# A change to a kernel

A Trainium2 kernel in raw Bass. Each change is traced through the code before it is run; then its result is given, and at the end why.

## The inputs

From the reference program:

~~~python
D_MODEL = 1024
BATCH = 1
SEQ = 1024
DEPTH = 1
ATT_HEADS = 16
ATT_HEAD_DIM = 64
KV_LATENT = 128
IDX_HEADS = 8
IDX_DIM = 64
TOPK_MAX = 256
Q_BLOCK = 128
REL_BUCKETS = 32
REL_MAX_DIST = 128
SSM_INNER = 2 * D_MODEL
SSM_HEAD_DIM = 64
SSM_HEADS = SSM_INNER // SSM_HEAD_DIM
SSM_GROUPS = 4
SSM_HEADS_PER_GROUP = SSM_HEADS // SSM_GROUPS
SSM_STATE = 128
SSM_CONV = 4
SSM_CHUNK = 128
SSM_XBC = SSM_INNER + 2 * SSM_GROUPS * SSM_STATE
FFN_DIM = 2816
FFN_CONV = 3
EPS = 1e-6
IN_SPLITS = (
    ATT_HEADS * ATT_HEAD_DIM,
    KV_LATENT,
    IDX_HEADS * IDX_DIM,
    IDX_DIM,
    IDX_HEADS,
    SSM_INNER,
    SSM_XBC,
    SSM_HEADS,
    D_MODEL,
    D_MODEL,
)
IN_COLS = sum(IN_SPLITS)
MEM_TOKENS = 256
ROPE_THETA = 10000.0
RMS_EPS = 1e-6
NEG_INF = -1e30
MLA_HEADS = 8
Q_LORA = 256
KV_LORA = 128
MLA_NOPE = 64
MLA_ROPE = 32
MLA_QK = MLA_NOPE + MLA_ROPE
MLA_V = 64
MLA_W = MLA_HEADS * MLA_V
DIFF_HEADS = 4
DIFF_D = 32
DIFF_V = 2 * DIFF_D
MEM_HEADS = 4
def setup_inputs(seed=0):
    out = dict(first_inputs(seed))
    for name, value in second_inputs(seed + 1).items():
        if name != "x":
            out[name + "_2"] = value
    return out
def setup_inputs(seed=0):
    import zlib
    import numpy as np
    out = dict(_drawn_inputs(seed))
    spreads = {}
    factors = {'kv_norm': 5.002,
     'conv_ssm_b': 6.474,
     'conv_ffn_b': 7.479,
     'norm_g_2': 8.0,
     'mla_q_norm_g_2': 8.0,
     'mla_kv_norm_g_2': 8.0,
     'mla_qn_g_2': 8.0,
     'mla_kn_g_2': 8.0,
     'diff_qn_g_2': 8.0,
     'diff_kn_g_2': 8.0,
     'diff_lambda_2': 3.97,
     'diff_subln_g_2': 8.0,
     'mem_norm_g_2': 8.0,
     'mem_qn_g_2': 8.0,
     'mem_kn_g_2': 8.0}
    for name, (base, spread) in spreads.items():
        noise = np.random.default_rng([zlib.crc32(name.encode()), seed]).standard_normal(out[name].shape)
        drawn = base * np.exp(spread * noise) if base else spread * noise
        out[name] = __import__('jax').numpy.asarray(drawn.astype(out[name].dtype))
    for name, factor in factors.items():
        out[name] = (out[name] * factor).astype(out[name].dtype)
    return out
~~~

## The kernel

This version passes the check below. Parts that the changes do not touch are left out, as marked.

~~~python
import math
from contextlib import ExitStack
import numpy as np
import concourse.bass as bass
from concourse import mybir
F32 = mybir.dt.float32
BF16 = mybir.dt.bfloat16
I32 = mybir.dt.int32
F32R = mybir.dt.float32r
ALU = mybir.AluOpType
ACT = mybir.ActivationFunctionType
AX = mybir.AxisListType
P = 128
S = 1024
D = 1024
TT = S // P
KT = D // P
EPS = 1e-6
HEADS, HD = 16, 64
LAT = 128
IDXH = 8
TOPK = 256
INNER = 2048
SSMH = 32
GROUPS = 4
HPG = SSMH // GROUPS
CONV = 4
FFN = 2816
FT = FFN // P
XT = (INNER + 2 * GROUPS * 128) // P
O_Q, O_C, O_QI, O_KI, O_WI, O_Z, O_X, O_DT, O_GA, O_GS = (
    0, 1024, 1152, 1664, 1728, 1736, 3784, 6856, 6888, 7912)
BUCKETS, REL_MAX = 32, 128
MEMT = 256
MLAH, NOPE, ROPE, MQK = 8, 64, 32, 96
DH, DD = 8, 32
MEMH = 4
LAM0 = 0.8 - 0.6 * math.exp(-0.3 * 0)
THETA = 10000.0
BIG = 1e30
LOW, TAKEN, SPLIT = -3e38, -3.4e38, -3.2e38
Kf = 1024
W_SLOTS = 8
EXTRA_SLOTS = (12, 13, 14, 15)
def bucket_table():
    n = np.maximum(255 - np.arange(384), 0)
    exact = BUCKETS // 2
    large = exact + (np.log(np.maximum(n, 1).astype(np.float32) / exact)
                     / math.log(REL_MAX / exact) * (BUCKETS - exact)).astype(np.int32)
    b = np.where(n < exact, n, np.minimum(large, BUCKETS - 1))
    out = (b[None, :] == np.arange(BUCKETS)[:, None]).astype(np.float32)
    out[BUCKETS - 1] -= 1.0
    return out
def hybrid_two_blocks(nc, t):
    ctx = ExitStack()
    with ctx:
        def sb(name, shape, dt=F32):
            return ctx.enter_context(nc.sbuf_tensor(name, shape, dt))
        def sem(name):
            return ctx.enter_context(nc.semaphore(name))
        arena_at = -(-nc.sbuf_base // 32) * 32
        arena = sb("arena", [P, 49 * Kf])
        rounded_tiles = {}
        def rounded(off):
            if off not in rounded_tiles:
                rounded_tiles[off] = nc.alloc_sbuf_tensor_at(f"rounded{off}", [P, Kf], F32R,
                                                             offset=arena_at + int(off * Kf) * 4)
            return rounded_tiles[off][:, :]
        def at(off, *shape):
            o, n = int(off * Kf), int(np.prod(shape))
            v = arena[:, o:o + n]
            if len(shape) == 2:
                v = v.rearrange("p (a b) -> p a b", b=shape[1])
            if len(shape) == 3:
                v = v.rearrange("p (a b c) -> p a b c", b=shape[1], c=shape[2])
            return v
# ... lines 77 to 79 left out
        after = scan[:, 1, :]
        ones = scan[:, 2, :]
        strip = sb("strip", [P, S], BF16)
# ... lines 83 to 87 left out
        dt, adt = dtbuf[:, :, 0, :], dtbuf[:, :, 1, :]
        cosb = dtbuf[:, :, 0, 0:16]
        sinb = dtbuf[:, :, 0, 16:32]
        stat = sb("stat", [P, 256])
        neghalf = sb("neghalf", [P, 1])
        negmax = sb("negmax", [P, 4])
        rsum = sb("rsum", [P, 8])
        rinv = sb("rinv", [P, 8])
        lam = sb("lam", [P, 8])
        head_gain = sb("head_gain", [P, 2])
        r_dtb, r_alog, r_dskip = rows[:, 0:32], rows[:, 32:64], rows[:, 64:96]
        r_qn, r_kn = rows[:, 96:192], rows[:, 192:288]
        r_dqn, r_dkn = rows[:, 288:320], rows[:, 320:352]
        sub_gain, head_pair = rows[:, 352:353], rows[:, 354:356]
        r_mqn, r_mkn = rows[:, 416:480], rows[:, 480:544]
        ROWS = [("dt_bias", r_dtb), ("a_log", r_alog), ("d_skip", r_dskip),
                ("mla_qn_g_2", r_qn), ("mla_kn_g_2", r_kn), ("diff_qn_g_2", r_dqn),
                ("diff_kn_g_2", r_dkn), ("mem_qn_g_2", r_mqn),
                ("mem_kn_g_2", r_mkn)]
        COLS = [("conv_ssm_w", 0, 0, CONV * XT), ("conv_ssm_b", 0, 96, XT), ("norm_mix", 0, 120, KT),
# ... lines 108 to 110 left out
        COL_ROWS = [128, 88, 88, 44]
        N_CONSTS = len(COLS) + 4
        def dram(name, shape):
            return nc.dram_tensor(name, shape, F32, kind="Internal").ap()
# ... lines 115 to 121 left out
        psum = ctx.enter_context(nc.psum_tensor("psum", [P, 8, 512], F32))
# ... lines 123 to 127 left out
        tile_of, before = {}, {}
        def bank(name, n=1):
            b = turn[0] if turn[0] + n <= 8 else 0
            turn[0] = (b + n) % 8
            before[name] = owner[b:b + n]
            used[b] += 1
            owner[b:b + n] = [(b, used[b])] * n
            tile_of[name] = (b, used[b], n)
            return psum_of(name)
        def psum_of(name):
            b, _, n = tile_of[name]
            return psum[:, b, :] if n == 1 else psum[:, b:b + n, :].rearrange("p a b -> p (a b)")
        def full(name):
            return filled[tile_of[name][0]]
        def completed(name):
            return filled[tile_of[name][0]], tile_of[name][1]
        def empty(name):
            return evacuated[tile_of[name][0]]
        def written(name):
            return evacuated[tile_of[name][0]], tile_of[name][1] + 1
        def vacated(name, k=0):
            b, count = before[name][k]
            return evacuated[b], count + 1
# ... lines 151 to 157 left out
        def slot_at(i):
            return 41 + i if i < W_SLOTS else EXTRA_SLOTS[i - W_SLOTS]
# ... lines 160 to 174 left out
        def loaded(name):
            i, count = weights[name]
            return wslot_in[i], count
        def weight_at(name, n):
            base = at(slot_at(weights[name][0]), Kf)
            return base[:, 0:(Kf // n) * n].rearrange("p (a b) -> p a b", b=n)
        def split(name):
            return weights_split, split_order.index(name) + 1
        def parts_at(name, n):
            i = weights[name][0]
            return [rounded(slot_at(s))[:, 0:(Kf // n) * n].rearrange("p (a b) -> p a b", b=n) for s in (i + 1, i)]
        def kp(ap):
            return ap.rearrange("(k p) n -> p k n", p=P)
        w_in = kp(t["w_in"][0])
        w_in2 = kp(t["w_in_2"][0])
        def w_cols(name, w, k0, kn, lo, n, gate=0, split=False):
            weight(name, [(kn, n, 0, n, w[:, k0:k0 + kn, lo:lo + n])], gate, split)
        def w_wide(name, w, kn, lo, n, gate=0, split=False):
            for k in range(0, kn, 2):
                w_cols((name, k), w, k, 2, lo, n, gate, split)
# ... lines 195 to 197 left out
        C_N = LAT + IDXH + SSMH
# ... lines 199 to 233 left out
        for c, (lo, n) in enumerate(IN2):
# ... lines 235 to 252 left out
        exp_ready = sem("exp_ready")
        probs_ready = sem("probs_ready")
# ... lines 255 to 283 left out
        x3_out = sem("x3_out")
        pos_in = sem("pos_in")
        dn_spent = sem("dn_spent")
        angle = sem("angle")
        trig = sem("trig")
        w_small_in = sem("w_small_in")
        heads_ready = sem("heads_ready")
        sq_ready = sem("sq_ready")
        sq_made = sem("sq_made")
        out_done = sem("out_done")
        hT = at(0, KT, S)
        x_tok = at(8, TT, D)
        hs = at(16, 2, D)
        qT = at(8, KT, S)
        attT = qT
        zbuf = at(37.5, 4, 512)
        qiT, kiT = at(18, 4, S), at(22, S)
        ckvT = at(24, LAT * TT)
        score_off = {}
# ... lines 303 to 320 left out
        def rings(l_off, p_offs, pt_off):
            return ([at(l_off + n, S) for n in range(2)], [at(q, S) for q in p_offs],
                    [at(pt_off + n, S) for n in range(3)])
# ... lines 324 to 328 left out
        def xbc_at(j):
            return xsT[:, j, :] if j < 16 else bT[:, j - 16, :] if j < 20 else cT[:, j - 20, :]
# ... lines 331 to 357 left out
        memx, memT, memkv, kmT = (at(8, 2, D), at(10, KT, MEMT), at(40, 2, 512),
                                   scan[:, :, :].rearrange("p (a c) b -> p a (c b)", a=2))
# ... lines 360 to 363 left out
        pA, pB, zT = at(8, TT, 416), at(24, TT, 1024), at(32, KT, S)
        trigT = [at(13 + 0.125 * n, TT, 16) for n in range(5)]
        invf, posf, pos_i = at(13.75, 16), at(13.8125, TT), at(13.875, TT).bitcast(I32)
        lamv = at(14, 4, 32)
        dsq = at(14.5, 768)
        vM = at(12, TT, 512)
        qTm, kTm = at(0, MLAH, S), at(16, MLAH, S)
        cqT, ckv2T = at(41, 2, S), at(43, S)
        wuq, wukv = at(44, 2, 768), at(45.5, D)
        qtok, ktok = [at(46.5, 768), at(48, 768)], [at(47.25, 768), at(11.25, 768)]
        htmp = at(48.75, 256)
        probs2 = [at(off, S) for off in (47, 48, 8, 9, 10, 11)]
        pT2 = [at(41, 4, 512), at(43, 8, 512)]
        odT, odsq, rs_wide = at(16, 2, S), at(18, 2, S), at(20, 2, TT, P)
        xo = at(24, TT, D)
        y2hi, y2lo = [[rounded(off + k) for k in range(KT)] for off in (0, 32)]
        stat_col, stat_n, stat_at = {}, {}, {}
        squared_n = {}
        def chain(name, col, width, by_act=False):
            stat_n[name] = len(stat_n) + 1
            stat_at[name] = (col, width)
# ... lines 385 to 416 left out
        def high(name):
            return high_made, part_order.index(name) + 1
        def parts(name):
            return parts_made, part_order.index(name) + 1
        def down_step(c, k):
            return c * (FT - 1) + k + 1
        def stat_of(name, k=None):
            col, width = stat_at[name]
            return stat[:, col:col + width] if k is None else stat[:, col + k:col + k + 1]
        def rooted(name):
            return rstd_ready, stat_n[name]
        def bc(ap, n, axis=2):
            shape = list(ap.shape)
            return ap.unsqueeze(axis).broadcast_to(shape[:axis] + [n] + shape[axis:])
        block = ctx.enter_context(nc.Block())
        def chunks(n):
            return [(lo, min(n, lo + 512)) for lo in range(0, n, 512)]
        def unit(ph, i, nk, q, k, v, **more):
            return dict(ph=ph, i=i, nk=nk, q=q, k=k, v=v, **more)
        units1 = []
        for i in range(TT):
            for h in range(HEADS):
                r, j = 64 * (h % 2), h // 2
                units1.append(unit(
                    "a", i, i + 1, qT[r:r + 64, j, i * P:(i + 1) * P],
                    lambda lo, hi, r=r, j=j: kT[r:r + 64, j, lo:hi],
                    lambda b, h=h: v[:, b, h * 64:h * 64 + 64], h=h,
                    mask=strip[:, (7 - i) * P:S] if i < 2 else negmask[:, score_off[i]:score_off[i] + (i + 1) * P]))
        N1 = len(units1)
        subs2 = []
        for h in range(MLAH):
            for i in range(TT):
                subs2.append(unit(
                    "m", i, i + 1, qTm[0:MQK, h, i * P:(i + 1) * P],
                    lambda lo, hi, h=h: kTm[0:MQK, h, lo:hi],
                    lambda b, h=h: vM[:, b, (h // 2) * P:(h // 2 + 1) * P], h=h, mask=strip[:, (7 - i) * P:S]))
        for h in range(DH // 2):
            for i in range(TT):
                for m in (2 * h, 2 * h + 1):
                    r, j = 32 * (m % 4), m // 4
                    subs2.append(unit(
                        "d", i, i + 1, pB[r:r + 32, i, j * P:(j + 1) * P],
                        lambda lo, hi, r=r, j=j: pB[r:r + 32, lo // P:hi // P, 256 + j * P:256 + (j + 1) * P],
                        lambda b, h=h: pB[:, b, 512 + (h // 2) * P:512 + (h // 2 + 1) * P], h=h, m=m,
                        mask=strip[:, (7 - i) * P:S]))
        for h in range(MEMH):
            for i in range(TT):
                r, j = 64 * (h % 2), h // 2
                subs2.append(unit(
                    "e", i, 2, pB[r:r + 64, i, 768 + j * P:768 + (j + 1) * P],
                    lambda lo, hi, r=r, j=j: kmT[r:r + 64, j, lo:hi],
                    lambda b, h=h: memkv[:, b, 256 + (h // 2) * P:256 + (h // 2 + 1) * P], h=h, mask=strip[:, 0:256]))
        def first_map(u):
            return u["ph"] == "d" and u["m"] % 2 == 0
        def sweep_of(u):
            return "PV", u["ph"], u["h"], u["i"] // 4
        blocks2 = [n for n, u in enumerate(subs2) if not first_map(u)]
        sweeps2 = [n for n in blocks2 if subs2[n]["i"] % 4 == 3]
        T_LAG, PV_LAG = 3, 5
        def probs_slot(n):
            return n % len(probs2)
        def sweep_before(n):
            done = [m for m in sweeps2 if m < n and subs2[m]["i"] // 4 == subs2[n]["i"] // 4]
            return sweep_of(subs2[done[-1]]) if done else None
        turned_at = {n + T_LAG: n for n in blocks2}
        summed_at = {n + PV_LAG: n for n in sweeps2}
        STEPS2 = len(subs2) + PV_LAG + 2
        pair_end = {j: max(n for n in sweeps2 if subs2[n]["ph"] == "d" and subs2[n]["h"] == 2 * j + 1) + PV_LAG + 1
                    for j in range(2)}
        def last_group(u):
            return (u["nk"] - 1) // 4
        def end_phase(eng):
            eng.drain()
            eng.sem_inc(phase_done, 1)
        @block.tensor
        def _(pe):
            def mm(out, lhsT, rhs, start=True, stop=True):
                return pe.matmul(out, lhsT, rhs, start=start, stop=stop)
            def tr(out, src):
                n = src.shape[0]
                return pe.transpose(out, src, ident[0:n, 0:n])
            def four(name, blocks):
                out = bank(name)
                pe.wait_ge(*vacated(name))
                for n, src in enumerate(blocks):
                    last = tr(out[:, n * P:(n + 1) * P], src)
                last.then_inc(full(name), 1)
# ... lines 504 to 529 left out
            def three(out, whigh, wlow, xhigh, xlow, first, last):
                mm(out, whigh, xlow, first, False)
                mm(out, whigh, xhigh, False, False)
                return mm(out, wlow, xhigh, False, last)
# ... lines 534 to 575 left out
            def attend(units, base, after_block):
                n = len(units)
                pending = None
                for s in range(n + 4):
# ... lines 580 to 590 left out
                    if 0 <= s - 2 < n:
                        u, g = units[s - 2], base + s - 2
                        probs = A1[1][g % 3]
                        pe.wait_ge(exp_ready, g + 1)
                        for grp in range(last_group(u) + 1):
                            out = bank(("T", g, grp))
                            pe.wait_ge(*vacated(("T", g, grp)))
                            for b in range(4 * grp, min(4 * grp + 4, u["nk"])):
                                last = tr(out[:, (b - 4 * grp) * P:(b - 4 * grp + 1) * P], probs[:, b * P:(b + 1) * P])
                            last.then_inc(full(("T", g, grp)), 1)
                    if 0 <= s - 3 < n:
                        u, g = units[s - 3], base + s - 3
                        pT = A1[2][g % 3]
                        pe.wait_ge(*written(("T", g, last_group(u))))
                        out = bank(("O", g))
                        pe.wait_ge(*vacated(("O", g)))
# ... lines 607 to 621 left out
            def norm_tiles(key, src, n0, tiles, before=None):
                for tt in tiles:
                    pe.wait_ge(scaled, n0 + tt + 1)
                    for half in range(2):
                        four((key, tt, half), [src[:, tt % 2, (4 * half + n) * P:(4 * half + n + 1) * P] for n in range(4)])
# ... lines 627 to 689 left out
            def att_transposed(i):
                pe.wait_ge(*written(("O", HEADS * i + HEADS - 1)))
                for half in range(2):
                    four(("aT", i, half), [att[:, 0, (4 * half + n) * P:(4 * half + n + 1) * P] for n in range(4)])
# ... lines 694 to 734 left out
            NG = TT * GROUPS
# ... lines 736 to 862 left out
                        last.then_inc(full((key, tt - 1, half)), 1)
            end_phase(pe)
            pe.wait_ge(phase_done, 4 * 9)
            for s in range(STEPS2):
                if s < len(subs2):
                    u, name = subs2[s], ("S", N1 + s)
                    out = bank(name, 1 if u["nk"] <= 4 else 2)
                    pe.wait_ge(*vacated(name))
                    pe.wait_ge(*vacated(name, -1))
                    for lo, hi in chunks(u["nk"] * P):
                        last = mm(out[:, lo:hi], u["q"], u["k"](lo, hi))
                    last.then_inc(full(name), 1)
                if s in turned_at:
                    n = turned_at[s]
                    u = subs2[n]
                    probs = probs2[probs_slot(n)]
                    pe.wait_ge(probs_ready, blocks2.index(n) + 1)
                    for grp in range(last_group(u) + 1):
                        four(("T", N1 + n, grp), [probs[:, b * P:(b + 1) * P] for b in range(4 * grp, min(4 * grp + 4, u["nk"]))])
                if s in summed_at:
                    n = summed_at[s]
                    u, name = subs2[n], sweep_of(subs2[n])
                    first = 4 * (u["i"] // 4)
                    pT = pT2[u["i"] // 4]
                    pe.wait_ge(*written(("T", N1 + n, last_group(u))))
                    out = bank(name)
                    pe.wait_ge(*vacated(name))
                    for b in range(u["nk"]):
                        lo = max(0, b - first) * P if u["ph"] != "e" else 0
                        last = mm(out[:, lo:512], u["v"](b), pT[:, b, lo:512], b == 0, b == u["nk"] - 1)
                    last.then_inc(full(name), 1)
                for j in range(2):
                    if s == pair_end[j] + 2:
                        pe.wait_ge(sub_squared, j + 1)
                        out = bank(("ss", j))
                        pe.wait_ge(*vacated(("ss", j)))
                        for tt in range(TT):
                            last = mm(out[:, 2 * tt:2 * tt + 2], odsq[:, j, tt * P:(tt + 1) * P], head_pair)
                        last.then_inc(full(("ss", j)), 1)
# ... lines 902 to 910 left out
        def _(sp):
            def row_ap(name):
                a = t[name][0] if len(t[name].shape) > 1 else t[name]
                return a.rearrange("(k p) -> k p", p=P) if len(a.shape) == 1 else a.rearrange("j (k p) -> (j k) p", p=P)
# ... lines 915 to 927 left out
            def relative_bias():
                sp.wait_ge(*written("bias"))
                src = bias_row[0:HEADS, :].unsqueeze(1).broadcast_to([HEADS, P, 384])
                sp.dma_start(bias_d, src).then_inc(bias_out, 16)
                sp.wait_ge(bias_out, 16)
                src = bass.AP(bias_d.tensor, P - 1, [[384 - 1, P], [P * 384, HEADS], [1, 256]])
                sp.dma_start(biasT, src).then_inc(bias_in, 16)
            def gate_rows():
                sp.wait_ge(phase_done, 4 * 3)
                for c in range(TT):
                    if c:
                        sp.wait_ge(gated, GROUPS * c)
                    sp.dma_start(zc, z_d[c * P:(c + 1) * P, :]).then_inc(z_in, 16)
            def branch_inputs():
                sp.wait_ge(*completed(("so", 0, KT - 1)))
                sp.dma_start(attTd.rearrange("p k s -> p (k s)"), attT_d).then_inc(back_in[1], 16)
            def tokens_again():
                sp.wait_ge(phase_done, 4 * 1)
                sp.dma_start(hT.rearrange("p k s -> p (k s)"), hT_d).then_inc(back_in[0], 16)
            def residual():
                sp.wait_ge(*completed(("ao", KT - 1)))
                sp.dma_start(x1E, t["x"][0].rearrange("(a p) n -> p a n", p=P)).then_inc(x_again, 16)
            def mla_weights():
                sp.wait_ge(phase_done, 4 * 8)
                sp.dma_start(wuq, kp(t["w_uq_2"][0])).then_inc(w_small_in, 16)
                sp.dma_start(wukv, t["w_ukv_2"][0]).then_inc(w_small_in, 16)
# ... lines 954 to 971 left out
        def _(pool):
            def power(*names):
                for name in names:
                    pool.wait_ge(mean_ready, stat_n[name])
                    v = stat_of(name)
                    pool.tensor_tensor(out=v, in0=v, in1=neghalf[:, 0:1].broadcast_to(list(v.shape)),
                                       op=ALU.pow).then_inc(rstd_ready, 1)
            def split_weights(*names):
                for name in names:
                    n = 416 if name[0] == ("in2", 0) else P
                    raw = weight_at(name, n)
                    high_part, low_part = parts_at(name, n)
                    pool.wait_ge(*loaded(name))
                    pool.tensor_copy(high_part, raw)
                    pool.drain()
                    pool.tensor_tensor(out=low_part, in0=raw, in1=high_part.bitcast(F32),
                                       op=ALU.subtract).then_inc(weights_split, 1)
# ... lines 989 to 1015 left out
            NG = TT * GROUPS
            for n in range(NG + 5):
                c, g = n // GROUPS, n % GROUPS
                if n < NG:
# ... lines 1020 to 1024 left out
                    for part, out in zip(adt_parts, step[n % 2]):
                        ins = pool.tensor_tensor(out=out.rearrange("p (h l) -> p h l", l=P), in0=bc(tri[:, :], HPG, 1),
                                                 in1=bc(part[:, c, HPG * g:HPG * (g + 1)].bitcast(F32), P), op=ALU.mult)
                    ins.then_inc(step_made, 1)
                m = n - 2
                if GROUPS <= m < NG - GROUPS:
# ... lines 1031 to 1094 left out
        def _(act):
            def copy(out, name, src=None, func=ACT.Copy, scale=1.0):
                act.wait_ge(*completed(name))
                src = psum_of(name) if src is None else src
                act.activation(out, src, func, scale=scale).then_inc(empty(name), 1)
            def high_part(out, src):
                return act.activation(out, src, ACT.Copy).then_inc(high_made, 1)
            def square_sum(name, src, junk, k=None):
                act.drain()
                ins = act.activation(junk, src, ACT.Square, accum_out=stat_of(name, k))
                return ins
            def scale_tile(name, key, src, buf, tt, first=False):
                if not first and tt >= 2:
                    act.wait_ge(*completed((key, tt - 2, 1)))
                act.wait_ge(*rooted(name))
                r = stat_of(name)
                act.activation(buf[:, tt % 2, :], src, ACT.Copy, scale=r).then_inc(scaled, 1)
# ... lines 1112 to 1226 left out
            NG = TT * GROUPS
# ... lines 1228 to 1265 left out
            def gate_again(n):
                act.dma_start(gate, gate_d[n // KT, n % KT]).then_inc(gate_in, 16)
# ... lines 1268 to 1330 left out
            for k in range(FT):
# ... lines 1332 to 1337 left out
                if k == 12:
                    act.wait_ge(angle, 1)
                    act.activation(trigT[3], trigT[1], ACT.Sin)
                    act.activation(trigT[4], trigT[1], ACT.Sin, scale=0.5)
                    act.activation(lam[:, 2:4], lam[:, 0:2], ACT.Exp).then_inc(trig, 1)
            copy(kmT.rearrange("p a b -> p (a b)"), ("kmT",))
            act.wait_ge(*completed(("dn", 1, TT - 1)))
# ... lines 1345 to 1404 left out
                    for half in range(2):
                        name = (key, tt - 1, half)
                        copy(dst[0:MQK, 4 * half:4 * half + 4, (tt - 1) * P:tt * P], name,
                             psum_of(name)[0:MQK, :].rearrange("p (a b) -> p a b", b=P), scale=head_gain[0:MQK, n:n + 1])
            end_phase(act)
            act.wait_ge(phase_done, 4 * 9)
            for s in range(STEPS2):
                if s < len(subs2):
                    u, g = subs2[s], N1 + s
                    act.wait_ge(*written(("S", g)))
                    p = probs2[probs_slot(s)][:, 0:u["nk"] * P]
                    act.activation(p, p, ACT.Exp, scale=-1.0, bias=negmax[:, s % 4:s % 4 + 1],
                                   accum_out=rsum[:, s % 8:s % 8 + 1]).then_inc(exp_ready, 1)
                if s in turned_at:
                    n = turned_at[s]
                    u = subs2[n]
                    pT = pT2[u["i"] // 4]
                    if u["i"] % 4 == 0 and sweep_before(n) is not None:
                        act.wait_ge(*completed(sweep_before(n)))
                    here = slice((u["i"] % 4) * P, (u["i"] % 4 + 1) * P)
                    for grp in range(last_group(u) + 1):
                        name = ("T", N1 + n, grp)
                        m = min(4, u["nk"] - 4 * grp)
                        copy(pT[:, 4 * grp:4 * grp + m, here], name,
                             psum_of(name)[:, 0:m * P].rearrange("p (a b) -> p a b", b=P))
                for j in range(2):
                    if s == pair_end[j] + 1:
                        act.wait_ge(*written(("PV", "d", 2 * j + 1, 1)))
                        act.activation(odsq[:, j, :], odT[:, j, :], ACT.Square).then_inc(sub_squared, 1)
            end_phase(act)
            act.wait_ge(phase_done, 4 * 10)
            act.dma_start(xo.rearrange("p a n -> p (a n)"), x3_d).then_inc(back_in[3], 16)
# ... lines 1437 to 1439 left out
        def _(dve):
            def tt_(out, a, b, op):
                return dve.tensor_tensor(out=out, in0=a, in1=b, op=op)
            def stt(out, a, scalar, b, op0, op1):
                return dve.scalar_tensor_tensor(out=out, in0=a, scalar=scalar, in1=b, op0=op0, op1=op1)
            def mean(name, n):
                v = stat_of(name)
                dve.tensor_scalar(v, v, 1.0 / n, EPS, ALU.mult, ALU.add).then_inc(mean_ready, 1)
            def heads(ap, n):
                return ap.rearrange("p (h c) -> p h c", h=n)
            def with_gain(key, dst, m, col, tiles):
                for tt in tiles:
                    for half in range(2):
                        dve.wait_ge(*completed((key, tt, half)))
                        src = psum_of((key, tt, half)).rearrange("p (a b) -> p a b", b=P)
                        g = cols[:, m, col + 4 * half:col + 4 * half + 4]
                        tt_(dst[:, 4 * half:4 * half + 4, tt * P:(tt + 1) * P], src, bc(g, P), ALU.mult).then_inc(empty((key, tt, half)), 1)
            def low_part(name, out, src, high_part):
                dve.wait_ge(*high(name))
                return tt_(out, src, high_part.bitcast(F32), ALU.subtract).then_inc(parts_made, 1)
# ... lines 1460 to 1463 left out
            for m, r in enumerate(COL_ROWS):
                ins = dve.tensor_copy(cols[:, m, 0:r], src[:, m * P:m * P + r])
            ins.then_inc(empty("cols"), 1)
            dve.wait_ge(*completed("bias"))
            dve.tensor_copy(bias_row[0:HEADS, :], psum_of("bias")[0:HEADS, 0:384]).then_inc(empty("bias"), 1)
            dve.drain()
            for n in range(TT):
# ... lines 1471 to 1481 left out
            dve.wait_ge(*rooted("ckv"))
            tt_(c_lat, c_lat, bc(stat_of("ckv"), LAT), ALU.mult).then_inc(heads_ready, 1)
            n = 0
            for i in range(2, TT):
                nk = (i + 1) * P
                sc = scores[:, score_off[i]:score_off[i] + nk]
                for h in range(IDXH):
                    dve.wait_ge(*written(("ix", i, h)))
                    w = craw[:, i, LAT + h:LAT + h + 1]
                    if h == 0:
                        dve.tensor_scalar(sc, rel[:, n % 2, 0:nk], w, None, ALU.mult).then_inc(relu_used, 1)
                    else:
                        stt(sc, rel[:, n % 2, 0:nk], w, sc, ALU.mult, ALU.add).then_inc(relu_used, 1)
                    dve.drain()
                    n += 1
# ... lines 1497 to 1509 left out
            for i, sc in enumerate(score_rows, 2):
                dve.tensor_scalar(negmask[:, score_off[i]:score_off[i] + (i + 1) * P], sc, SPLIT, BIG, ALU.is_gt, ALU.mult)
            dve.wait_ge(rows_in, 16 * len(ROWS))
            f0, f1, f2, f3 = dtmp
            tt_(dt, craw[:, :, LAT + IDXH:LAT + IDXH + SSMH], bc(r_dtb, TT, 1), ALU.add)
# ... lines 1515 to 1543 left out
            for tt in range(TT):
                for half in range(2):
                    dve.wait_ge(*completed(("v", tt, half)))
                    dve.tensor_copy(v[:, tt, half * 512:half * 512 + 512], psum_of(("v", tt, half))).then_inc(empty(("v", tt, half)), 1)
            dve.wait_ge(bias_in, 16)
            def attend(units, base):
                n = len(units)
                for s in range(n + 3):
                    if s < n:
# ... lines 1553 to 1559 left out
                        if g >= 2:
                            dve.wait_ge(exp_ready, g - 1)
                        dve.tensor_tensor_reduce(
                            out=A1[0][g % 2][:, 0:w], in0=out[:, 0:w], in1=u["mask"], scale=1.0, scalar=3e38,
                            op0=ALU.add, op1=ALU.min, accum_out=negmax[:, g % 4:g % 4 + 1]).then_inc(empty(("S", g)), 1)
                    if s >= 3:
                        u, g = units[s - 3], base + s - 3
# ... lines 1567 to 1595 left out
            NG = TT * GROUPS
# ... lines 1597 to 1610 left out
            def ssd_mix(n):
                c, g = n // GROUPS, n % GROUPS
                dve.wait_ge(*written(("sg", c, g)))
                m = heads(mix[n % 2], HPG)
                tail = m[:, :, P - 1:P].broadcast_to([P, HPG, 64])
                if c < TT - 1:
                    if n >= 2:
                        dve.wait_ge(*completed(("st", (n - 2) // GROUPS, (n - 2) % GROUPS)))
                    tt_(heads(xds[n % 2], HPG), heads(xdt[c % 2][:, g * 512:(g + 1) * 512], HPG), tail, ALU.mult)
                    dve.drain()
                tt_(m, m, bc(cbm[c % 2][:, g * P:(g + 1) * P], HPG, 1), ALU.mult).then_inc(mixed, 1)
# ... lines 1622 to 1681 left out
            def add_to(x, key, c, tt):
                part = x[:, tt, c * 512:(c + 1) * 512]
                dve.wait_ge(*completed((key, c, tt)))
                tt_(part, part, psum_of((key, c, tt)), ALU.add).then_inc(empty((key, c, tt)), 1)
# ... lines 1686 to 1700 left out
            def gate_times_value(j):
                dve.wait_ge(silu_made, j + 1)
                tt_(actT[:, j, :], actT[:, j, :], accF[j % 2], ALU.mult)
# ... lines 1704 to 1823 left out
            tt_(pA[:, :, 0:256], pA[:, :, 0:256], bc(cc[:, 0:TT], 256), ALU.mult)
            tt_(pA[:, :, 256:384], pA[:, :, 256:384], bc(cc[:, TT:2 * TT], 128), ALU.mult).then_inc(heads_ready, 1)
            def rotate(x, tt, n, tmp):
                c = cosb[:, tt, :].unsqueeze(1).unsqueeze(1).broadcast_to([P, n, 2, 16])
                s = sinb[:, tt, :].unsqueeze(1).unsqueeze(1).broadcast_to([P, n, 2, 16])
                tm = tmp[:, 0:n * 32].rearrange("p (h a c) -> p h a c", a=2, c=16)
                tt_(tm, x, s, ALU.mult)
                tt_(x, x, c, ALU.mult)
                dve.drain()
                tt_(x[:, :, 0, :], x[:, :, 0, :], tm[:, :, 1, :], ALU.subtract)
                return tt_(x[:, :, 1, :], x[:, :, 1, :], tm[:, :, 0, :], ALU.add)
# ... lines 1835 to 1867 left out
            for tt in range(TT):
                q = heads(pB[:, tt, 768:1024], 4)
                ins = tt_(q, q, bc(r_mqn, 4, 1), ALU.mult)
            ins.then_inc(heads_ready, 1)
            dve.drain()
            end_phase(dve)
            def head_squares(tt):
                for n, (key, name, w) in enumerate((("mq", ("uq", tt), MQK), ("mk", ("ukv", tt), 128))):
                    squares = psum_of(name)[:, 0:MLAH * w].rearrange("p (h c) -> p h c", c=w)[:, :, 0:MQK]
                    dve.wait_ge(sq_made, 2 * tt + n + 1)
                    dve.reduce_sum(stat_of((key, tt)), squares, axis=AX.X).then_inc(empty(name), 1)
                    dve.drain()
                    mean((key, tt), MQK)
            head_squares(0)
            for tt in range(TT):
                sides = (("mq", qtok[tt % 2], r_qn), ("mk", ktok[tt % 2], r_kn))
                for key, x, gain in sides:
# ... lines 1885 to 1889 left out
                    dve.drain()
                    rotate(xh[:, :, 64:96].rearrange("p h (a c) -> p h a c", a=2), tt, MLAH, htmp).then_inc(heads_ready, 1)
                    dve.drain()
                if tt < TT - 1:
                    head_squares(tt + 1)
            end_phase(dve)
            dve.wait_ge(phase_done, 4 * 9)
            for s in range(STEPS2):
                if s < len(subs2):
                    u, name = subs2[s], ("S", N1 + s)
                    w = u["nk"] * P
                    dve.wait_ge(*completed(name))
                    held = s - len(probs2)
                    if held >= 0 and not first_map(subs2[held]):
                        dve.wait_ge(*completed(("T", N1 + held, last_group(subs2[held]))))
                    dve.tensor_tensor_reduce(
                        out=probs2[probs_slot(s)][:, 0:w], in0=psum_of(name)[:, 0:w], in1=u["mask"], scale=1.0, scalar=3e38,
                        op0=ALU.add, op1=ALU.min, accum_out=negmax[:, s % 4:s % 4 + 1]).then_inc(empty(name), 1)
                n = s - 2
                if n in blocks2:
                    u = subs2[n]
                    w = u["nk"] * P
                    p = probs2[probs_slot(n)][:, 0:w]
                    r = rinv[:, n % 8:n % 8 + 1]
                    dve.wait_ge(exp_ready, N1 + n + 1)
                    if u["ph"] != "d":
                        dve.reciprocal(r, rsum[:, n % 8:n % 8 + 1])
                        dve.drain()
                        dve.tensor_scalar(p, p, r, None, ALU.mult).then_inc(probs_ready, 1)
                    else:
                        p0, r0 = probs2[probs_slot(n - 1)][:, 0:w], rinv[:, n % 8 - 1:n % 8]
# ... lines 1921 to 1923 left out
                        dve.drain()
                        stt(p, p0, r0, p, ALU.mult, ALU.add).then_inc(probs_ready, 1)
                if s - 1 in summed_at:
                    u = subs2[summed_at[s - 1]]
# ... lines 1928 to 1932 left out
                    if u["ph"] == "d":
                        dve.tensor_copy(odT[half, h // 2, here], o).then_inc(empty(name), 1)
                    else:
                        z = zT[half, h // 2 + (6 if u["ph"] == "e" else 0), here]
                        tt_(z, o, z, ALU.mult).then_inc(empty(name), 1)
                for j in range(2):
                    sums = stat_of(("sub", j))
                    if s == pair_end[j] + 3:
                        dve.wait_ge(*completed(("ss", j)))
                        dve.tensor_copy(sums, psum_of(("ss", j))[:, 0:2 * TT]).then_inc(empty(("ss", j)), 1)
                        dve.drain()
                        mean(("sub", j), 64)
                    if s == pair_end[j] + 6:
                        dve.wait_ge(*rooted(("sub", j)))
                        dve.tensor_copy(rs_wide[:, j, :, :].rearrange("p a (h c) -> p (a h) c", c=64),
                                        bc(sums, 64)).then_inc(sub_spread, 1)
                    if s == pair_end[j] + 9:
                        for half in range(2):
                            name, here = ("sr", j, half), slice(512 * half, 512 * half + 512)
                            dve.wait_ge(*completed(name))
                            stt(odT[:, j, here], psum_of(name), sub_gain, odT[:, j, here],
                                ALU.mult, ALU.mult).then_inc(empty(name), 1)
                            dve.drain()
                            tt_(zT[:, 4 + j, here], zT[:, 4 + j, here], odT[:, j, here], ALU.mult)
# ... lines 1957 to 1964 left out
_INS = ["x", "rel_bias", "norm_mix", "w_in", "kv_norm", "w_uk", "w_uv", "conv_ssm_w", "conv_ssm_b", "dt_bias",
# ... lines 1966 to 1969 left out
def kernel(**inputs):
    import concourse.bacc as bacc
    from concourse.bass_utils import run_bass_kernel_spmd
    nc = bacc.Bacc("TRN2", target_bir_lowering=False, num_devices=1)
    arrays = {name: np.ascontiguousarray(inputs[name]) for name in _INS}
    arrays["buckets"] = bucket_table()
    t = {name: nc.dram_tensor(f"in_{name}", a.shape, mybir.dt.from_np(a.dtype), kind="ExternalInput").ap()
         for name, a in arrays.items()}
    t["out"] = nc.dram_tensor("out_0", (1, S, D), F32, kind="ExternalOutput").ap()
    hybrid_two_blocks(nc, t)
    r = run_bass_kernel_spmd(nc, [{f"in_{name}": a for name, a in arrays.items()}], core_ids=[0])
    return r.results[0]["out_0"]
~~~

## The check

Each version is built for the chip and then run in the instruction-level simulator with its race detector on. The run must end, and the outputs must be finite and agree with the reference within bounds. A version can fail by a data race, a semaphore race, a deadlock, NaN or inf, wrong values, a read of memory that it has not written, or a refusal by the build. The simulator fills memory that was never written with NaN and refuses most reads of bytes that still belong to an earlier tile. The race detector takes semaphore waits and drains, with what follows from them, as order. Queue order serves between TensorE's matmuls and transposes, except in the row-tile case below; on another engine it does not order a compute instruction's write after an earlier compute instruction's read, whatever the distance. It also counts as data races, when nothing orders them, two engines on one PSUM bank and 32-partition quadrant, reads included; two matmuls from different row tiles of one tiling mode into one bank and quadrant; and two Pool instructions in which different Q7 cores both read or both write the same 16 partitions, the cores being counted from each operand's start partition. A wait on an engine's compute instruction covers its earlier compute instructions. Most reads of SBUF or PSUM bytes last written under another tensor's name are refused, padding included.

## Change 1, to the kernel above

~~~diff
--- before.py
+++ after.py
@@ -94,6 +94,7 @@
         rsum = sb("rsum", [P, 8])
         rinv = sb("rinv", [P, 8])
         lam = sb("lam", [P, 8])
+        negmax4, rsum4, rinv4 = [[stat[:, 98 + 12 * m + 4 * n:102 + 12 * m + 4 * n] for n in range(3)] for m in range(3)]
         head_gain = sb("head_gain", [P, 2])
         r_dtb, r_alog, r_dskip = rows[:, 0:32], rows[:, 32:64], rows[:, 64:96]
         r_qn, r_kn = rows[:, 96:192], rows[:, 192:288]
@@ -290,6 +291,7 @@
         heads_ready = sem("heads_ready")
         sq_ready = sem("sq_ready")
         sq_made = sem("sq_made")
+        maximum4 = sem("maximum4")
         out_done = sem("out_done")
         hT = at(0, KT, S)
         x_tok = at(8, TT, D)
@@ -372,7 +374,7 @@
         wuq, wukv = at(44, 2, 768), at(45.5, D)
         qtok, ktok = [at(46.5, 768), at(48, 768)], [at(47.25, 768), at(11.25, 768)]
         htmp = at(48.75, 256)
-        probs2 = [at(off, S) for off in (47, 48, 8, 9, 10, 11)]
+        probs2 = [at(off, S) for off in (47, 48, 8, 9, 10, 11)] + [at(off, S) for off in range(8)]
         pT2 = [at(41, 4, 512), at(43, 8, 512)]
         odT, odsq, rs_wide = at(16, 2, S), at(18, 2, S), at(20, 2, TT, P)
         xo = at(24, TT, D)
@@ -442,7 +444,7 @@
                     lambda lo, hi, r=r, j=j: kT[r:r + 64, j, lo:hi],
                     lambda b, h=h: v[:, b, h * 64:h * 64 + 64], h=h,
                     mask=strip[:, (7 - i) * P:S] if i < 2 else negmask[:, score_off[i]:score_off[i] + (i + 1) * P]))
-        N1 = len(units1)
+        N1, N_MLA = len(units1), MLAH * TT
         subs2 = []
         for h in range(MLAH):
             for i in range(TT):
@@ -460,21 +462,24 @@
                         lambda b, h=h: pB[:, b, 512 + (h // 2) * P:512 + (h // 2 + 1) * P], h=h, m=m,
                         mask=strip[:, (7 - i) * P:S]))
         for h in range(MEMH):
-            for i in range(TT):
+            for i in (3, 7):
                 r, j = 64 * (h % 2), h // 2
                 subs2.append(unit(
-                    "e", i, 2, pB[r:r + 64, i, 768 + j * P:768 + (j + 1) * P],
-                    lambda lo, hi, r=r, j=j: kmT[r:r + 64, j, lo:hi],
-                    lambda b, h=h: memkv[:, b, 256 + (h // 2) * P:256 + (h // 2 + 1) * P], h=h, mask=strip[:, 0:256]))
+                    "e", i, 2 * 4, [pB[r:r + 64, i - 3 + n, 768 + j * P:768 + (j + 1) * P] for n in range(4)],
+                    kmT[r:r + 64, j, :],
+                    lambda b, h=h: memkv[:, b, 256 + (h // 2) * P:256 + (h // 2 + 1) * P], h=h, four=len(subs2) % 3))
         def first_map(u):
             return u["ph"] == "d" and u["m"] % 2 == 0
         def sweep_of(u):
             return "PV", u["ph"], u["h"], u["i"] // 4
         blocks2 = [n for n, u in enumerate(subs2) if not first_map(u)]
+        subs4 = [n for n, u in enumerate(subs2) if u["ph"] == "e"]
         sweeps2 = [n for n in blocks2 if subs2[n]["i"] % 4 == 3]
-        T_LAG, PV_LAG = 3, 5
+        T_LAG, PV_LAG = 5, 7
         def probs_slot(n):
-            return n % len(probs2)
+            return n % 6 if n < N_MLA else 6 + (n - N_MLA) % 8
+        def held_by(s):
+            return s - 6 if 6 <= s < N_MLA else s - 8 if s >= N_MLA + 8 else None
         def sweep_before(n):
             done = [m for m in sweeps2 if m < n and subs2[m]["i"] // 4 == subs2[n]["i"] // 4]
             return sweep_of(subs2[done[-1]]) if done else None
@@ -869,8 +874,12 @@
                     out = bank(name, 1 if u["nk"] <= 4 else 2)
                     pe.wait_ge(*vacated(name))
                     pe.wait_ge(*vacated(name, -1))
-                    for lo, hi in chunks(u["nk"] * P):
-                        last = mm(out[:, lo:hi], u["q"], u["k"](lo, hi))
+                    if u["ph"] == "e":
+                        for n, q in enumerate(u["q"]):
+                            last = mm(out[:, n * MEMT:(n + 1) * MEMT], q, u["k"])
+                    else:
+                        for lo, hi in chunks(u["nk"] * P):
+                            last = mm(out[:, lo:hi], u["q"], u["k"](lo, hi))
                     last.then_inc(full(name), 1)
                 if s in turned_at:
                     n = turned_at[s]
@@ -878,7 +887,8 @@
                     probs = probs2[probs_slot(n)]
                     pe.wait_ge(probs_ready, blocks2.index(n) + 1)
                     for grp in range(last_group(u) + 1):
-                        four(("T", N1 + n, grp), [probs[:, b * P:(b + 1) * P] for b in range(4 * grp, min(4 * grp + 4, u["nk"]))])
+                        spots = [2 * m + grp for m in range(4)] if u["ph"] == "e" else range(4 * grp, min(4 * grp + 4, u["nk"]))
+                        four(("T", N1 + n, grp), [probs[:, b * P:(b + 1) * P] for b in spots])
                 if s in summed_at:
                     n = summed_at[s]
                     u, name = subs2[n], sweep_of(subs2[n])
@@ -887,9 +897,10 @@
                     pe.wait_ge(*written(("T", N1 + n, last_group(u))))
                     out = bank(name)
                     pe.wait_ge(*vacated(name))
-                    for b in range(u["nk"]):
+                    keys = 2 if u["ph"] == "e" else u["nk"]
+                    for b in range(keys):
                         lo = max(0, b - first) * P if u["ph"] != "e" else 0
-                        last = mm(out[:, lo:512], u["v"](b), pT[:, b, lo:512], b == 0, b == u["nk"] - 1)
+                        last = mm(out[:, lo:512], u["v"](b), pT[:, b, lo:512], b == 0, b == keys - 1)
                     last.then_inc(full(name), 1)
                 for j in range(2):
                     if s == pair_end[j] + 2:
@@ -1411,19 +1422,35 @@
             for s in range(STEPS2):
                 if s < len(subs2):
                     u, g = subs2[s], N1 + s
-                    act.wait_ge(*written(("S", g)))
                     p = probs2[probs_slot(s)][:, 0:u["nk"] * P]
-                    act.activation(p, p, ACT.Exp, scale=-1.0, bias=negmax[:, s % 4:s % 4 + 1],
-                                   accum_out=rsum[:, s % 8:s % 8 + 1]).then_inc(exp_ready, 1)
+                    if u["ph"] == "e":
+                        act.wait_ge(maximum4, subs4.index(s) + 1)
+                        held = held_by(s)
+                        if not first_map(subs2[held]):
+                            act.wait_ge(*completed(("T", N1 + held, last_group(subs2[held]))))
+                        for n in range(4):
+                            ins = act.activation(p[:, n * MEMT:(n + 1) * MEMT], psum_of(("S", g))[:, n * MEMT:(n + 1) * MEMT],
+                                                 ACT.Exp, scale=-1.0, bias=negmax4[u["four"]][:, n:n + 1],
+                                                 accum_out=rsum4[u["four"]][:, n:n + 1])
+                        act.drain()
+                        act.sem_inc(empty(("S", g)), 1)
+                        act.sem_inc(exp_ready, 1)
+                    else:
+                        act.wait_ge(*written(("S", g)))
+                        act.activation(p, p, ACT.Exp, scale=-1.0, bias=negmax[:, s % 4:s % 4 + 1],
+                                       accum_out=rsum[:, s % 8:s % 8 + 1]).then_inc(exp_ready, 1)
                 if s in turned_at:
                     n = turned_at[s]
                     u = subs2[n]
                     pT = pT2[u["i"] // 4]
-                    if u["i"] % 4 == 0 and sweep_before(n) is not None:
+                    if (u["i"] % 4 == 0 or u["ph"] == "e") and sweep_before(n) is not None:
                         act.wait_ge(*completed(sweep_before(n)))
                     here = slice((u["i"] % 4) * P, (u["i"] % 4 + 1) * P)
                     for grp in range(last_group(u) + 1):
                         name = ("T", N1 + n, grp)
+                        if u["ph"] == "e":
+                            copy(pT[:, grp, :], name)
+                            continue
                         m = min(4, u["nk"] - 4 * grp)
                         copy(pT[:, 4 * grp:4 * grp + m, here], name,
                              psum_of(name)[:, 0:m * P].rearrange("p (a b) -> p a b", b=P))
@@ -1899,14 +1926,25 @@
                     u, name = subs2[s], ("S", N1 + s)
                     w = u["nk"] * P
                     dve.wait_ge(*completed(name))
-                    held = s - len(probs2)
-                    if held >= 0 and not first_map(subs2[held]):
-                        dve.wait_ge(*completed(("T", N1 + held, last_group(subs2[held]))))
-                    dve.tensor_tensor_reduce(
-                        out=probs2[probs_slot(s)][:, 0:w], in0=psum_of(name)[:, 0:w], in1=u["mask"], scale=1.0, scalar=3e38,
-                        op0=ALU.add, op1=ALU.min, accum_out=negmax[:, s % 4:s % 4 + 1]).then_inc(empty(name), 1)
+                    held = held_by(s)
+                    if u["ph"] == "e":
+                        dve.tensor_reduce(negmax4[u["four"]], psum_of(name).rearrange("p (a b) -> p a b", b=MEMT),
+                                          axis=AX.X, op=ALU.min).then_inc(maximum4, 1)
+                    else:
+                        if held is not None and not first_map(subs2[held]):
+                            dve.wait_ge(*completed(("T", N1 + held, last_group(subs2[held]))))
+                        dve.tensor_tensor_reduce(
+                            out=probs2[probs_slot(s)][:, 0:w], in0=psum_of(name)[:, 0:w], in1=u["mask"], scale=1.0, scalar=3e38,
+                            op0=ALU.add, op1=ALU.min, accum_out=negmax[:, s % 4:s % 4 + 1]).then_inc(empty(name), 1)
                 n = s - 2
-                if n in blocks2:
+                if n in blocks2 and subs2[n]["ph"] == "e":
+                    p = probs2[probs_slot(n)].rearrange("p (a b) -> p a b", b=MEMT)
+                    r4 = rinv4[subs2[n]["four"]]
+                    dve.wait_ge(exp_ready, N1 + n + 1)
+                    dve.reciprocal(r4, rsum4[subs2[n]["four"]])
+                    dve.drain()
+                    tt_(p, p, bc(r4, MEMT), ALU.mult).then_inc(probs_ready, 1)
+                elif n in blocks2:
                     u = subs2[n]
                     w = u["nk"] * P
                     p = probs2[probs_slot(n)][:, 0:w]
~~~

### Trace

1. Hunks in order.
- `negmax4, rsum4, rinv4`: nine 4-column views of `stat`, columns 98 to 133.
- `maximum4`: a new semaphore.
- `probs2`: eight more rows, `at(0)` to `at(7)`.
- `N_MLA` = 64.
- The "e" units: 32 become 8 (i = 3 and 7), with four query tiles each.
- `subs4`, `T_LAG` 3 to 5, `PV_LAG` 5 to 7, `probs_slot`, `held_by`.
- PE: four 256-column matmuls for "e"; transposes pick blocks `2*m+grp`; PV uses 2 key blocks.
- ACT: "e" takes four Exp from PSUM, then drain and two `sem_inc`; whole-bank copies to `pT`.
- DVE: "e" takes a min reduce and a 4-wide normalisation.

2. Unit numbers. MLA is 0..63, "d" is 4*8*2 = 64 units, 64..127, and "e" is 128..135. `STEPS2` = 136+7+2 = 145, so steps run 0..144. The last turn is 135+5 = 140, the last PV is 142, and its evacuation at `s - 1 in summed_at` is 143. `pair_end[1]` = 127+7+1 = 135, and its last use, `s == pair_end[j] + 9`, is 144. That is the last step that exists, so nothing is dropped. `pair_end[0]` = 95+8 = 103.

3. Views. `rows` m=0,1,2 give bases 98, 110, 122, each with offsets 0, 4, 8; no two overlap, and the end is 134 of 256. Do other `stat` chains live there during this phase? The `chain` calls are in left-out lines (385 to 416), so the columns of `("sub", j)` cannot be read. The earlier phases' statistics are behind `phase_done, 4 * 9`. The printed lines show no clash.

4. New rows and `qTm = at(0, MLAH, S)`. Unit 64 uses slot 6 = `at(0)`, unit 71 uses slot 13 = `at(7)`, which holds head 7's queries. DVE writes them after `dve.wait_ge(*completed(name))` for S(64) or later. Those matmuls follow S(63) on the PE, and matmuls complete in program order by the Trainium skill's TensorE page, so every `qTm` read is over. The ACT writes of `qTm` lie behind the phase barrier. `y2hi` uses the same bytes, but nothing printed inside this loop touches it; the ring's rows are all under `arena`.

5. The MLA ring with the longer lag. DVE step s waits for T(s-6), which PE issues at step s-1, after S(s-1). T(s-6) needs `probs_ready` from DVE step s-4. Step 20 waits for T(14), issued in PE step 19, which needs DVE step 16. No cycle there.

6. The "d" ring. s = 72 gives held 64, a first map, so no T wait; its reader is `stt(p, p0, ...)` at DVE step 67, and the `dve.drain()` of step 69 follows it before step 72. s = 73 gives held 65, and waits for T(65) from PE step 70. `p0` is slot n-1: for n = 65, slots 6 and 7. For n = 127, (63)%8 = 7, slots 12 and 13. Adjacent in every case.

7. `pT` reuse. ACT copies T(n) at step n+5. MLA n = 8 needs PV(3), issued at PE step 10, before 13. n = 65 needs PV(59) at 66. n = 73 needs PV(63) at 70. For "e", n = 130 needs PV(128), PE step 135, in the same step as T(130). Does PV(128) wait on something ACT does only after that? It waits for the copy of T(128) at ACT step 133, and for its bank. Step 135 takes S 2 banks, T 2, PV 1; the PV bank's previous owner is about eight banks back, in step 134, whose S is released by ACT step 134. The wrap that skips bank 7 shortens this by at most one bank, so the owner is still not T(130). It closes.

8. Banks elsewhere. S(s+1) may need PV of PE step s-1, released in DVE step s, which needs only S(s), T(s-6) or T(s-8), and exp(s-2). T in step s may need that same PV; S(s) is already issued. `ss` is issued at 137, after `sub_squared` at ACT 136, which needs the PV(127) evacuation in DVE 135. The `sr` matmul lines are left out (902 to 910); DVE spreads at 141 and reads at 144.

9. "e" scores. `q` is `pB[r:r+64, i-3+n, ...]`, [64,128]; `k` is `kmT[r:r+64, j, :]`, 256 wide. Outputs are columns 0, 256, 512, 768, so two per bank and none crosses. Each is start and stop alone; the second start clears bits, not data, by the Trainium skill's PSUM page. All four use one row tile. nk = 8 gives two banks, with both `vacated` waits present.

10. "e" maximum and Exp. DVE waits for S, and reduces `[P,4,256]` by min into `[P,4]`: one PSUM input, fp32, legal. The old mask was `strip[:, 0:256]`; for i = 7 the whole strip serves as a causal mask over 1024 keys, so its first columns add nothing for the keys before the diagonal. Dropping it keeps the values. ACT waits `maximum4` = 1..8, which also brings S by way of the DVE wait. DVE and ACT reads of the banks are therefore ordered. Release by `act.drain()` then `sem_inc(empty(...))` is a completion signal, and PE cannot reuse the bank earlier.

11. ACT writes p at s = 128, held 120, a first map. Is DVE's read of `p0` at step 123 ordered with the ACT write? DVE's reduce at step 128 is later, and the wait on it covers earlier DVE work. s = 129, held 121: ACT waits for T(121), PE step 126. s = 135, held 127: T(127) is from PE step 132. All earlier than needed.

12. Rings of three. `four` = 128%3 = 2, then 0, 1, 2. `negmax4` of 128 is rewritten by DVE at 131; DVE step 130 waited `exp_ready` N1+129. `rsum4` is rewritten by ACT 131, after `maximum4` from DVE 131, beyond the reciprocal of step 130. `rinv4` is rewritten at DVE 133, and the drains of steps 131 and 132 follow the multiply of 130. `exp_ready` still rises once per unit, always from ACT, the added one after a drain.

13. Normalising and transposing. p is `[P,4,256]`, `bc(r4, MEMT)` matches. Group grp takes blocks 2m+grp, that is query tile m and key block grp, and puts it at column m*128. `copy(pT[:, grp, :], name)` copies 512 columns. PV then sums b = 0, 1 with `memkv` b and closes at `keys - 1`. The layout agrees with `sweep_of` ("PV","e",h,i//4); the slices of the evacuation are in left-out lines but depended on `i // 4` sweeps before too, with i = 3 and 7 as now.

14. Shadowed names. PE's and ACT's inner `n` are reassigned under `turned_at` and `summed_at`. DVE sets `n = s - 2` after its unit code, and the "e" branch reads `subs2[n]` itself. No unit without `mask` reaches `u["mask"]`.

15. Weighing. No printed line gives a cycle, an unordered pair or a wrong index. The riskiest new access is ACT's Exp into a slot whose old content DVE or PE read; `act.wait_ge(maximum4, ...)` and the T(held) wait close it. The residue is the unseen `stat` column map. The forecast is a pass.

Verdict before the run: it passes the check (chance of passing: 84 in 100).

### Result

The version passed the check. It also gave the right result on a Trainium2 chip.

## Why change 1 passed

A near version failed with a data race:

~~~text
RaceCondition: Single-core race (core 0)
READ(arena) without proper synchronization with prior op WRITE(arena) which is DVE instruction #2738, but this READ is only synchronized with DVE instructions through #2736.
Prior Instruction I-25808 : DVE TensorTensor out=[dt.float32@arena_set+40960:[[50176, 128], [1, 1024]]] in=[dt.float32@arena_set+40960:[[50176, 128], [1, 1024]], dt.float32@stat_set+122:[[256, 128], [1, 4], [0, 256]]] op=AluOpType.mult  update:S[probs_ready]++1
[cut]
~~~

From that version to this one:

~~~diff
--- before.py
+++ after.py
@@ -375,5 +375,5 @@
         qtok, ktok = [at(46.5, 768), at(48, 768)], [at(47.25, 768), at(11.25, 768)]
         htmp = at(48.75, 256)
-        probs2 = [at(off, S) for off in (47, 48, 8, 9, 10, 11, 40)]
+        probs2 = [at(off, S) for off in (47, 48, 8, 9, 10, 11)] + [at(off, S) for off in range(8)]
         pT2 = [at(41, 4, 512), at(43, 8, 512)]
         odT, odsq, rs_wide = at(16, 2, S), at(18, 2, S), at(20, 2, TT, P)
@@ -445,5 +445,5 @@
                     lambda b, h=h: v[:, b, h * 64:h * 64 + 64], h=h,
                     mask=strip[:, (7 - i) * P:S] if i < 2 else negmask[:, score_off[i]:score_off[i] + (i + 1) * P]))
-        N1 = len(units1)
+        N1, N_MLA = len(units1), MLAH * TT
         subs2 = []
         for h in range(MLAH):
@@ -478,5 +478,7 @@
         T_LAG, PV_LAG = 5, 7
         def probs_slot(n):
-            return n % len(probs2)
+            return n % 6 if n < N_MLA else 6 + (n - N_MLA) % 8
+        def held_by(s):
+            return s - 6 if 6 <= s < N_MLA else s - 8 if s >= N_MLA + 8 else None
         def sweep_before(n):
             done = [m for m in sweeps2 if m < n and subs2[m]["i"] // 4 == subs2[n]["i"] // 4]
@@ -1424,5 +1426,5 @@
                     if u["ph"] == "e":
                         act.wait_ge(maximum4, subs4.index(s) + 1)
-                        held = s - len(probs2)
+                        held = held_by(s)
                         if not first_map(subs2[held]):
                             act.wait_ge(*completed(("T", N1 + held, last_group(subs2[held]))))
@@ -1925,10 +1927,10 @@
                     w = u["nk"] * P
                     dve.wait_ge(*completed(name))
-                    held = s - len(probs2)
+                    held = held_by(s)
                     if u["ph"] == "e":
                         dve.tensor_reduce(negmax4[u["four"]], psum_of(name).rearrange("p (a b) -> p a b", b=MEMT),
                                           axis=AX.X, op=ALU.min).then_inc(maximum4, 1)
                     else:
-                        if held >= 0 and not first_map(subs2[held]):
+                        if held is not None and not first_map(subs2[held]):
                             dve.wait_ge(*completed(("T", N1 + held, last_group(subs2[held]))))
                         dve.tensor_tensor_reduce(
~~~

The easiest place to break is where the longer probability ring puts its rows. The near version added `at(40)`, which is also `memkv`, `at(40, 2, 512)`: the memory values that every "e" sweep reads through `u["v"](b)`. With seven slots, unit 132 has 132 % 7 = 6, the row at 40. It also has `four` = 132 % 3 = 0, so `rinv4[0]`, `stat` column 122. The message names exactly these: a DVE multiply on arena element 40960 = 40*1024 with `stat_set+122`. The read is not named; likely it is a PE matmul of an earlier "e" sweep taking `memkv`. It was ordered only through DVE #2736, not #2738. Earlier units in that slot would also have overwritten the values (not run to a comparison).

Here units from 64 on use `at(0)` to `at(7)`, through `6 + (n - N_MLA) % 8`. Those rows held `qTm`, last read by S(63). DVE's first write, for unit 64, follows `dve.wait_ge(*completed(name))` on S(64), and the Trainium skill's TensorE page says matmuls complete in program order. Later reuse, 8 units back, is covered by the T wait on the unit `held_by` gives, or, where that unit is a first map, by the DVE drains and ACT's wait on `maximum4`. The rule comes from the code: a ring row must hold nothing that is still to be read.

The trace in hindsight. The forecast was right. Step 4 decided it: it names `qTm` as the old content of the new rows and closes its last reader, S(63), before unit 64 writes. Steps 6 and 11 settle reuse eight units back. No step compared the rows with `memkv`, where the near version broke, but this version's rows do not touch it. Step 3 rested on the left-out `chain` calls for the `stat` columns, step 8 on the left-out `sr` matmuls, and step 13 on the left-out slices of the evacuation. The pass shows no clash there in the simulator, and the chip's result was right.

To carry over. When a ring of scratch rows is lengthened inside a shared arena, look up every view over each added row and check that the last read of what was written through it before the ring comes before the ring's first write, for views read late in the same loop as well.
